# A change to a kernel

A Trainium2 kernel in raw Bass. Each change is traced through the code before it is run; then its result is given, and at the end why.

## The inputs

From the reference program:

~~~python
D_MODEL = 1024
BATCH = 1
SEQ = 512
DEPTH = 2
N_MIXERS = 2
POOL_WINDOWS = (2, 4, 8, 16)
N_POOL_GROUPS = len(POOL_WINDOWS)
POOL_GROUP_DIM = D_MODEL // N_POOL_GROUPS
HEAD_DIM = 64
N_HEADS = D_MODEL // HEAD_DIM
DIL_CONFIGS = ((128, 1), (512, 4), (2048, 16))
N_DIL_GROUPS = len(DIL_CONFIGS)
ATTN_WIDTH = N_HEADS * HEAD_DIM
QKV_WIDTH = N_DIL_GROUPS * 3 * ATTN_WIDTH
D_FF = 2816
MACARON_WEIGHT = 0.5
ALPHA = (2.0 * DEPTH) ** 0.25
BETA = (8.0 * DEPTH) ** -0.25
LN_EPS = 1e-5
MASK_VALUE = -1e30
RET_HEADS = 4
RET_DK = 64
RET_DV = 128
RET_CHUNK = 128
RET_THETA = 10000.0
DSA_HEADS = 8
DSA_KV_HEADS = 2
DSA_DH = 64
DSA_ROT = DSA_DH // 4
ROPE_THETA = 500000.0
IDX_HEADS = 4
IDX_DH = 64
IDX_ROT = IDX_DH // 4
TOPK_MAX = 256
Q_BLOCK = 128
GLA_HEADS = 4
GLA_DK = 64
GLA_DV = 128
GLA_RANK = 16
GLA_TAU = 16.0
GLA_CHUNK = 64
N_BRANCH = 3
RMS_EPS = 1e-6
RET_W = RET_HEADS * RET_DV
DSA_W = DSA_HEADS * DSA_DH
GLA_W = GLA_HEADS * GLA_DV
_drawn_inputs = setup_inputs
def setup_inputs(seed=0):
    out = dict(first_inputs(seed))
    for name, value in second_inputs(seed + 1).items():
        if name != "x":
            out[name + "_2"] = value
    return out
def setup_inputs(seed=0):
    import zlib
    import numpy as np
    out = dict(_drawn_inputs(seed))
    spreads = {}
    factors = {'pre_norm_2': 5.792,
     'post_norm_2': 8.0,
     'gla_w_lr_2': 8.0,
     'gla_b_lr_2': 49.888,
     'w_br_dsa_2': 4.236}
    for name, (base, spread) in spreads.items():
        noise = np.random.default_rng([zlib.crc32(name.encode()), seed]).standard_normal(out[name].shape)
        drawn = base * np.exp(spread * noise) if base else spread * noise
        out[name] = jnp.asarray(drawn.astype(out[name].dtype))
    for name, factor in factors.items():
        out[name] = (out[name] * factor).astype(out[name].dtype)
    return out
~~~

## The kernel

This version passes the check below. Parts that the changes do not touch are left out, as marked.

~~~python
from contextlib import ExitStack, contextmanager
import numpy as np
import concourse.bass as bass
from concourse import mybir
from concourse.alu_op_type import AluOpType as ALU
ACT = mybir.ActivationFunctionType
AX = mybir.AxisListType
F32 = mybir.dt.float32
F32R = mybir.dt.float32r
I32 = mybir.dt.int32
U8 = mybir.dt.uint8
P = 128
# ... lines 13 to 93 left out
        self.sem, self.made, self.rolled = sem, 0, None
    def now(self):
        return self.made if self.rolled is None else self.rolled + self.made
    def up(self, ins):
        ins.then_inc(self.sem, 1)
        self.made += 1
        return self.now()
@contextmanager
def rolled(eng, count, raised):
    with eng.Fori(0, count) as i:
        before = {}
# ... lines 105 to 110 left out
        assert s.made == made + per, (s.sem, s.made - made, per)
        s.made, s.rolled = made + per * count, outer
AHEAD = 5
LOG_EXP = "natural_log_exp_and_others"
PLAIN = 4
# ... lines 116 to 122 stand in the diff
WHOLE = KT - 2
TAIL = KT + 2
NORM = dict(zsum_ready=1, mean_ready=1, shifted=KT, tail_mm=2, sq_ready=TAIL, sums_ready=2, off_ready=2, off_squared=2, var_part=2, var_ready=2,
            logs=2, std_ready=2, centred=2 * KT, t_ready=2 * KT, x_ready=KT, xh_ready=2 * KT, acts=2 * KT)
POOL_ORDER = (1, 2, 3, 0)
POOL_TILES = tuple(2 * g + m for g in POOL_ORDER for m in range(2))
POOLED = dict(u_ready=KT, mixed=KT, mixed_hi=KT, mixed_lo=KT, y_full=KT, y_hi=KT, y_lo=KT, z_ready=KT + 2)
QUAD_PAIRS = 2 * 4
ATTN_PAIRS = QUADS * QUAD_PAIRS
ATTN = dict(scored=ATTN_PAIRS, near_done=ATTN_PAIRS, sc_ready=3 * ATTN_PAIRS, nbias=2 * ATTN_PAIRS, probs=2 * ATTN_PAIRS, normed=2 * ATTN_PAIRS,
# ... lines 133 to 144 left out
MIXER = dict(scored=DSA_PAIRS, sc_ready=DSA_PAIRS, nbias=DSA_PAIRS, probs=2 * DSA_PAIRS, normed=2 * DSA_PAIRS,
# ... lines 146 to 154 left out
class Stage:
    def __init__(self, kind, index, per, base, chunk0):
        self.kind, self.index, self.per, self.base, self.chunk0 = kind, index, per, base, chunk0
        self.index_in_kind = 0
    def at(self, name, n):
        return self.base.get(name, 0) + n
# ... lines 161 to 166 left out
PRIMED = dict(acc=4, w_lo=8, gate_act=2, hid=2, hid_lo=2, z_ready=4)
SIGNALS = ("acc w_hi w_lo gate_act hid hid_hi hid_lo z_ready zsum_ready mean_ready shifted tail_mm sums_ready off_ready off_squared var_ready logs centred sq_ready "
           "var_part std_ready t_ready x_ready xh_ready acts dve_step act_step "
           "u_ready y_mm mixed mixed_hi mixed_lo y_full y_hi y_lo "
           "scored near_done qk_low sc_ready nbias probs t_done pt_copied pv_done normed lin_ev o_hi o_lo "
# ... lines 172 to 178 stand in the diff
        self.plan(stages)
        sb = self.sb
        self.zero = sb("zero", [P, 1])
        self.ones = sb("ones", [P, P])
        self.eps = sb("eps", [P, 6])
# ... lines 184 to 193 left out
        sb("border", [P, (-(-(-nc.sbuf_base // 32) * 32) % LINE) // 4])
        self.x = sb("x", [P, KT, T])
        self.xh = sb("xh", [P, KT, T], F32R)
        with ExitStack() as own:
            self.squares = sb("squares", [P, KT, T], ctx=own)
# ... lines 199 to 206 stand in the diff
        self.zsum, self.std = self.stats[:, 0], self.stats[:, 1]
        self.ps = ctx.enter_context(nc.psum_tensor("ps", [P, 8, T], F32))
        sem = lambda n: ctx.enter_context(nc.semaphore(n))
        self.s = {n: Signal(sem(n)) for n in SIGNALS}
        for n, v in PRIMED.items():
# ... lines 212 to 223 left out
    def sb(self, name, shape, dt=F32, ctx=None):
        return (ctx or self.ctx).enter_context(self.nc.sbuf_tensor(name, shape, dt))
    def plan(self, stages):
        self.stages, self.segments, chunk = [], [], 0
        self.combined, self.after_combined = {}, set()
        base = dict(PRIMED)
        for kind, index in stages:
            per, segs = self.describe(kind)(index)
            self.stages.append(Stage(kind, index, per, dict(base), chunk))
            self.stages[-1].index_in_kind = sum(o.kind == kind for o in self.stages) - 1
            if self.seven(kind, index):
                for n in range(COMBINED):
                    self.combined[chunk + PLAIN + n] = (self.stages[-1], n)
# ... lines 237 to 248 left out
    def describe(self, kind):
        return dict(start=self.stage_start, ffn=self.stage_ffn, pool=self.stage_pool, attn=self.stage_attn,
                    mixer=self.stage_mixer, end=self.stage_end)[kind]
    def allocate(self):
        kinds = {s.kind for s in self.stages}
        self.mixes = "mixer" in kinds
        for kind, make in (("ffn", self.memory_ffn), ("pool", self.memory_pool), ("attn", self.memory_attn),
                           ("mixer", self.memory_mixer)):
            if kind in kinds:
                with ExitStack() as own:
# ... lines 259 to 265 left out
        out, at = [], 0
# ... lines 267 to 276 left out
    def each_chunk(self, eng, raised, body):
        for c0, count, loads in self.segments:
# ... lines 279 to 281 left out
            else:
                n = len(loads)
                with rolled(eng, count, {self.s[k]: n * per for k, per in raised.items()}) as i:
# ... lines 285 to 299 left out
    def pool_weights(self, pool):
        s = self.s
        pool.wait_ge(self.setup, 1)
        def split(c, turn, slot, parts, i):
            if isinstance(c, int) and c in self.combined:
                self.pool_units(pool, c)
                return
            n = sum(part[2] * part[4] for part in parts)
            raw, hi, lo = (b[:, slot, 0:n] for b in (self.w_raw, self.wh, self.wl))
            first = 0 if len(parts[0]) == 6 else parts[0][2] * parts[0][4]
            pool.wait_ge(self.landed[slot][0], turn * 16 + 16)
            pool.wait_ge(s["acc"].sem, 2 * c + (3 if isinstance(c, int) and c in self.after_combined else 2))
            parts = [slice(q * n // 4, (q + 1) * n // 4) for q in range(4)]
            zero, done = self.zero[:, 0:1].to_broadcast([P, n // 4]), []
            def high(q):
                if (q + 1) * n // 4 > first >= q * n // 4:
                    pool.wait_ge(self.landed[slot][1], turn * 16 + 16)
                done.append(s["w_hi"].up(pool.tensor_tensor(hi[:, parts[q]], raw[:, parts[q]], zero, ALU.subtract)))
            def low(q):
                pool.wait_ge(s["w_hi"].sem, done[q])
                s["w_lo"].up(pool.tensor_tensor(lo[:, parts[q]], raw[:, parts[q]], hi[:, parts[q]].bitcast(F32), ALU.subtract))
            high(0)
            for q in range(1, 4):
                high(q)
                low(q - 1)
            low(3)
        self.each_chunk(pool, dict(w_hi=4, w_lo=4), split)
    def acc(self, c, half):
        return PRIMED["acc"] + 2 * c + half + 1
    def wait_chunk(self, pe, c, quarter=3):
        pe.wait_ge(self.s["w_lo"].sem, PRIMED["w_lo"] + 4 * c + quarter + 1)
# ... lines 331 to 336 left out
    def product(self, pe, slot, k, width, c0, out, xs, start=True, stop=True, before=None, count=True, t0=0, order=None):
        xh, xl = xs
        order = order or range(k)
        for t in order:
# ... lines 341 to 343 left out
            for q, (a, b) in enumerate(((self.wh, xh), (self.wh, xl), (self.wl, xh))):
# ... lines 345 to 349 left out
    def x_tile(self, pe, st, later=0):
# ... lines 351 to 353 left out
    def stage_start(self, index):
        return dict(xh_ready=2 * KT, acts=KT), []
# ... lines 356 to 366 left out
    def wait_consts(self, eng):
        eng.wait_ge(self.consts_in, 16 * len(self.consts()))
    def act_start(self, act, st):
        act.sem_inc(self.s["gate_act"].sem, PRIMED["gate_act"])
        src = self.dram["x_t"].rearrange("(k p) t -> p k t", p=P)
# ... lines 372 to 392 left out
    def dve_start(self, dve, st):
        nc, s = self.nc, self.s
        for n in ("hid", "hid_lo", "z_ready"):
# ... lines 396 to 400 left out
        for k in range(KT):
            dve.wait_ge(s["xh_ready"].sem, st.at("xh_ready", 2 * k + 2))
            s["acts"].up(nc.vector.tensor_tensor(self.xl[:, k], self.ps[:, 4 + k % 4], self.xh[:, k].bitcast(F32), ALU.subtract))
# ... lines 404 to 410 left out
    def pe_begin(self, pe, st):
        s, start = self.s, self.stages[0]
        xh, xl = self.x_parts()
        for n in range(2):
            c = st.chunk0 + n
# ... lines 416 to 450 left out
    def pe_half_sums(self, pe, st, h, parts=(0, 1, 2)):
# ... lines 452 to 470 left out
    def pe_first(self, pe, st, residue=False):
        s, c = self.s, st.chunk0
        before = self.stages[self.stages.index(st) - 1]
# ... lines 474 to 476 left out
        for h in range(2):
            for step in range(2 * KT):
                for n in range(2):
# ... lines 480 to 489 left out
                    for m in range(2):
                        out = self.half(self.ps[:, 2 * n + m], h, residue)
                        w = slice(k * 256 + m * P, k * 256 + m * P + P)
                        for q, (a, b) in enumerate(((self.wh, xh), (self.wh, xl), (self.wl, xh))):
# ... lines 494 to 498 left out
    def pe_last(self, pe, st, chunks, xs, residue=False, sums=None):
        s = self.s
        xh, xl = xs
        at = 0
        sums = sums or self.pe_half_sums
        for n, (c, k, ready) in enumerate(chunks):
# ... lines 505 to 508 left out
            for m, h in (((0, 0), (1, 0), (0, 1), (1, 1)) if last else ((0, 0), (0, 1), (1, 0), (1, 1))):
# ... lines 510 to 512 left out
                for t in range(k):
# ... lines 514 to 516 left out
                    for q, (a, b) in enumerate(((self.wh, xh), (self.wh, xl), (self.wl, xh))):
# ... lines 518 to 527 left out
    def dve_norm_sums(self, dve, st, ev, out_done, residue=False):
# ... lines 529 to 661 left out
    def dve_norm(self, dve, st, tail):
# ... lines 663 to 665 left out
        def variance(h):
# ... lines 667 to 669 left out
            s["var_ready"].up(nc.vector.tensor_tensor(v, self.var(h), v, ALU.subtract))
        def centre(m, h):
# ... lines 672 to 674 left out
            s["centred"].up(nc.vector.tensor_tensor(x, x, self.off(h), ALU.subtract))
# ... lines 676 to 681 left out
        def low(m, h):
            if not splits:
                return
            dve.wait_ge(s["xh_ready"].sem, st.at("xh_ready", KT * h + m + 1))
            high, full, lo = self.split_views(st, m, h)
            s["acts"].up(nc.vector.scalar_tensor_tensor(lo, full, self.ln[:, 1, u, m:m + 1], high.bitcast(F32), ALU.add, ALU.subtract))
# ... lines 688 to 692 left out
        if splits:
            for m in range(KT):
# ... lines 695 to 697 left out
                if m:
                    low(m - 1, 0)
# ... lines 700 to 707 left out
            low(KT - 1, 0)
            for m in range(4, KT):
                centre(m, 1)
            for m in range(KT):
                scale(m, 1)
                if m:
                    low(m - 1, 1)
            low(KT - 1, 1)
# ... lines 716 to 746 left out
    def pe_entry(self, pe, st):
        s, c = self.s, st.chunk0
        before = self.stages[self.stages.index(st) - 1]
        for h in range(2):
# ... lines 751 to 761 left out
            for step in range(2 * KT):
                for n, width in ((0, 256), (1, P)):
# ... lines 764 to 768 left out
                    elif k == h == 0 and before.kind == "ffn":
# ... lines 770 to 773 left out
                    for m in range(width // P):
                        out = self.half(self.ps[:, self.IDX_K_BANK if n else m], h)
                        w = slice(k * width + m * P, k * width + m * P + P)
                        for q, (a, b) in enumerate(((self.wh, xh), (self.wh, xl), (self.wl, xh))):
# ... lines 778 to 792 left out
    def dve_entry_tiles(self, dve, st, h):
        nc, s, n = self.nc, self.s, st.index
        def low(m):
            dve.wait_ge(s["xh_ready"].sem, st.at("xh_ready", KT * h + m + 1))
            s["acts"].up(nc.vector.scalar_tensor_tensor(self.half(self.xl[:, m], h), self.half(self.mx_h[:, m], h), self.mod[:, n, m:m + 1],
                                                        self.half(self.xh[:, m], h).bitcast(F32), ALU.add, ALU.subtract))
        dve.wait_ge(s["e_std"].sem, st.at("e_std", h + 1))
        for m in range(KT):
            s["e_scaled"].up(nc.vector.scalar_tensor_tensor(self.half(self.mx_h[:, m], h), self.half(self.x[:, m], h), self.mod[:, n, KT + m:KT + m + 1],
                                                            self.entry_std(h), ALU.mult, ALU.mult))
            if m:
                low(m - 1)
        low(KT - 1)
# ... lines 806 to 810 left out
    def pe_exit_sums(self, pe, st, h, parts=(0, 1, 2)):
# ... lines 812 to 907 left out
    def stage_ffn(self, n):
# ... lines 909 to 917 left out
        norm = dict(NORM)
# ... lines 919 to 922 left out
        if self.seven("ffn", n):
# ... lines 924 to 930 left out
            return add(FFN, SEVEN, norm), [(1, pairs), (1, down)]
        return add(FFN, norm), [(FT // 2, pairs), (2, down)]
    def memory_ffn(self, own):
# ... lines 934 to 937 left out
        with ExitStack() as first:
            self.ada_raw = (self.sb("ada_raw", [P, 2, ADA_GROUP], F32, first), self.stats)
        self.tt_high = self.sb("tt_high", [P, 3, BLOCK, HALF], F32R, own)
        with ExitStack() as first:
            self.tt_full = self.sb("tt_full", [P, 3, BLOCK, HALF], F32, first)
        self.tt_low = self.sb("tt_low", [P, 3, BLOCK, HALF], F32R, own)
    def pe_ffn(self, pe, st):
        s, c0, ps = self.s, st.chunk0, self.ps
# ... lines 946 to 949 left out
        else:
            with rolled(pe, FT // 2 - 1, {s["acc"]: 4}) as i:
                for part, (c, freed) in enumerate(((c0 + 2, "gate_act"), (c0 + 3, "hid_lo"))):
                    for m in range(2):
                        pe.wait_ge(s[freed].sem, st.at(freed, m + 1) + 2 * i)
# ... lines 955 to 958 left out
        def ready(k):
            return lambda: pe.wait_ge(s["hid_lo"].sem, st.at("hid_lo", k))
# ... lines 961 to 983 left out
    def act_ffn(self, act, st):
        nc, s, c0 = self.nc, self.s, st.chunk0
# ... lines 986 to 992 left out
        with rolled(act, FT // 2, {s["gate_act"]: 2, s["hid_hi"]: 2}) as i:
            if ada:
                self.act_ada(act, i, (2, 3))
            for m in range(2):
                act.wait_ge(s["acc"].sem, self.acc(c0, m) + 4 * i)
                act.wait_ge(s["hid"].sem, st.at("hid", m - 1) + 2 * i)
                s["gate_act"].up(nc.scalar.activation(self.sg[:, m], self.ps[:, m], ACT.Silu))
# ... lines 1000 to 1013 left out
    def dve_ffn(self, dve, st):
        nc, s, c0 = self.nc, self.s, st.chunk0
# ... lines 1016 to 1037 left out
    def dve_hidden(self, dve, st, ada):
        nc, s, c0 = self.nc, self.s, st.chunk0
        with rolled(dve, FT // 2, {s["hid"]: 2, s["hid_lo"]: 2, **({s["ada_mul"]: KT, s["ada_turned"]: 2} if ada else {})}) as i:
            if ada:
                self.dve_ada_sum(dve, i)
            for m in range(2):
                dve.wait_ge(s["acc"].sem, self.acc(c0 + 1, m) + 4 * i)
                dve.wait_ge(s["gate_act"].sem, st.at("gate_act", m + 1) + 2 * i)
                product = self.ps[:, 2 + m]
                t = s["hid"].up(nc.vector.tensor_tensor(product, self.sg[:, m], product, ALU.mult))
                dve.wait_ge(s["hid"].sem, t)
                dve.wait_ge(s["hid_hi"].sem, st.at("hid_hi", m + 1) + 2 * i)
                s["hid_lo"].up(nc.vector.tensor_tensor(self.hid_l[:, 2 * i + m], product, self.hid_h[:, 2 * i + m].bitcast(F32), ALU.subtract))
# ... lines 1051 to 1056 stand in the diff
    def raw_block(self, c, i, j):
        return self.w_raw[:, c % 2].rearrange("p (j k i n) -> p j i k n", j=2, k=BLOCK, i=2)[:, j, i]
    def wait_landed(self, eng, c, part):
        eng.wait_ge(self.landed[c % 2][part], c // 2 * 16 + 16)
    def wait_units_free(self, eng, st, n, u):
        c = st.chunk0 + PLAIN + n
        if u >= 4:
            eng.wait_ge(self.s["acc"].sem, self.acc(c - 1, 1))
        else:
            eng.wait_ge(self.s["acc"].sem, self.acc(c - 1, 0) if n else self.acc(c - 2, 1))
    def t_full(self, name):
        if name == "T4":
            return self.sq[:].rearrange("p a (b t) -> p (a b) t", b=2)
        return self.tt_full[:, self.SUMS.index(name)]
    def t_parts(self, name):
        if name == "T4":
            return self.xh[:, 0:BLOCK, HALF:T], self.xl[:, 0:BLOCK, HALF:T]
# ... lines 1074 to 1084 stand in the diff
        s, c0 = self.s, st.chunk0
        for part in range(2):
            c = c0 + 2 + part
            for m in range(2):
                if part:
                    pe.wait_ge(s["gate_act"].sem, st.at("gate_act", m + 1))
                self.product(pe, c % 2, KT, 256, m * P, self.ps[:, (4, 0)[part] + m], self.x_parts(),
                             before=self.arrival(pe, c, KT) if m == 0 else None)
        for n in range(COMBINED):
            self.pe_products(pe, st, n)
        pe.wait_ge(s["gate_act"].sem, st.at("gate_act", FT))
    def pe_multiply(self, st, u, region, xs, first):
        hi, lo = self.unit(self.wh, st, u), self.unit(self.wl, st, u)
        xh, xl = xs
        for k in range(BLOCK):
            for q, (a, b) in enumerate(((hi, xh), (hi, xl), (lo, xh))):
                mm = self.nc.tensor.matmul(region, a[:, k], b[:, k], start=first and k == 0 and q == 0, stop=k == BLOCK - 1 and q == 2,
                                           skip_group_check=not first)
        return mm
    def pe_products(self, pe, st, n):
        s, c, bank = self.s, st.chunk0 + PLAIN + n, self.first_bank(n)
        ra, rc, rd, rb = (self.ps[:, bank + b, 0:HALF] for b in range(4))
        i = (PLAIN + n) // 2
        if n % 2:
            pe.wait_ge(s["hid_lo"].sem, st.at("hid_lo", 2 * i))
        else:
            pe.wait_ge(s["gate_act"].sem, st.at("gate_act", 2 * i))
        self.wait_chunk(pe, c, 0)
        s["multiplied"].up(self.pe_multiply(st, 0, ra, self.x_block(0, 0), True))
        pe.wait_ge(s["unit_lo"].sem, st.at("unit_lo", 3 * n + 1))
        if n == 0:
            pe.wait_ge(s["t_low"].sem, st.at("t_low", 3))
# ... lines 1117 to 1133 stand in the diff
        if i < 2:
            return self.ps[:, ((0, 2), (4, 0))[i][part] + m], (lambda a: a)
        bank = self.first_bank(part) + 2 * m
        return self.ps[:, bank:bank + 2, 0:HALF], (lambda a: a.rearrange("p (h t) -> p h t", h=2))
    def wait_tile(self, eng, st, i, part, m):
        if i < 2:
            eng.wait_ge(self.s["acc"].sem, self.acc(st.chunk0 + 2 * i + part, m))
        else:
            eng.wait_ge(self.s["joined"].sem, st.at("joined", 5 * (2 * i + part - PLAIN) + 5))
    def act_silu(self, act, st, i):
        s = self.s
        for m in range(2):
# ... lines 1146 to 1148 left out
            s["gate_act"].up(self.nc.scalar.activation(view(self.sg[:, m]), gate, ACT.Silu))
# ... lines 1150 to 1155 left out
    def dve_hidden_product(self, dve, st, i):
        s = self.s
        for m in range(2):
            up, view = self.hidden_views(i, 1, m)
            self.wait_tile(dve, st, i, 1, m)
            dve.wait_ge(s["gate_act"].sem, st.at("gate_act", 2 * i + m + 1))
            s["hid"].up(self.nc.vector.tensor_tensor(up, view(self.sg[:, m]), up, ALU.mult))
    def dve_hidden_low(self, dve, st, i):
        s = self.s
        for m in range(2):
            product, view = self.hidden_views(i, 1, m)
            dve.wait_ge(s["hid_hi"].sem, st.at("hid_hi", 2 * i + m + 1))
            s["hid_lo"].up(self.nc.vector.tensor_tensor(view(self.hid_l[:, 2 * i + m]), product, view(self.hid_h[:, 2 * i + m].bitcast(F32)), ALU.subtract))
    def act_units(self, act, st, n, units):
        s, c = self.s, st.chunk0 + PLAIN + n
        for u in units:
            if u == 0:
# ... lines 1173 to 1188 stand in the diff
        act.wait_ge(s["t_full"].sem, st.at("t_full", n + 1))
        if name == "T4":
            act.wait_ge(s["acc"].sem, self.acc(st.chunk0 + PLAIN - 1, 1))
        s["t_hi"].up(self.nc.scalar.activation(self.t_parts(name)[0], self.t_full(name), ACT.Copy))
    def act_seven(self, act, st):
        self.act_complete(act, st)
        for n, name in enumerate(self.SUMS):
            self.act_t_high(act, st, n, name)
# ... lines 1197 to 1216 stand in the diff
        dve.wait_ge(s["x_ready"].sem, st.at("x_ready", KT))
        s["t_full"].up(v.tensor_tensor(self.t_full("T1"), x(0, 1), x(0, 0), ALU.subtract))
        s["t_full"].up(v.tensor_tensor(self.t_full("T3"), x(1, 1), x(0, 1), ALU.subtract))
        dve.wait_ge(s["t_full"].sem, st.at("t_full", 1))
        s["t_full"].up(v.tensor_tensor(self.t_full("T2"), x(1, 1), self.t_full("T1"), ALU.subtract))
        dve.wait_ge(s["t_full"].sem, st.at("t_full", 3))
        s["t_full"].up(v.tensor_tensor(self.t_full("T4"), x(1, 0), self.t_full("T2"), ALU.subtract))
    def dve_t_low(self, dve, st, n, name):
        s = self.s
        dve.wait_ge(s["t_hi"].sem, st.at("t_hi", n + 1))
        if name == "T2":
# ... lines 1228 to 1253 stand in the diff
        s = self.s
        act.wait_ge(s["multiplied"].sem, st.at("multiplied", 5 * n + 1))
        if n > 1:
            act.wait_ge(s["joined"].sem, st.at("joined", 5 * n - 5))
        s["first_out"].up(self.nc.scalar.activation(self.partial(n, 0), self.ps[:, self.first_bank(n), 0:HALF], ACT.Copy))
    def dve_join(self, dve, st, n, step):
        s, v, c, bank = self.s, self.nc.vector, st.chunk0 + PLAIN + n, self.first_bank(n)
        ra, rc, rd, rb = (self.ps[:, bank + b, 0:HALF] for b in range(4))
        u2, u3 = self.partial(n, 0), self.partial(n, 1)
        done = lambda k: st.at("multiplied", 5 * n + k)
        if step == 0:
            dve.wait_ge(s["multiplied"].sem, done(2))
            dve.wait_ge(s["first_out"].sem, st.at("first_out", n + 1))
            ins = v.tensor_tensor(u2, u2, rb, ALU.add)
        elif step == 1:
            dve.wait_ge(s["multiplied"].sem, done(3))
            dve.wait_ge(s["joined"].sem, st.at("joined", 5 * n + 1))
            ins = v.tensor_tensor(u3, u2, rd, ALU.add)
        elif step == 2:
            dve.wait_ge(s["acc"].sem, self.acc(c, 0))
            dve.wait_ge(s["joined"].sem, st.at("joined", 5 * n + 2))
            ins = v.tensor_tensor(rb, u3, rc, ALU.add)
        elif step == 3:
            dve.wait_ge(s["multiplied"].sem, done(5))
            ins = v.tensor_tensor(rd, u2, rd, ALU.add)
        else:
            dve.wait_ge(s["acc"].sem, self.acc(c, 1))
            ins = v.tensor_tensor(rc, u2, rc, ALU.add)
        s["joined"].up(ins)
    def dve_seven(self, dve, st):
        self.dve_sums(dve, st)
        for n, name in enumerate(self.SUMS):
# ... lines 1286 to 1319 stand in the diff
        return {"ffn": [(0, 1), (2, 1), (3, 1), (5, 1)], "pool": [(1, 0)], "attn": [(4, 0)]}[kind][n]
    def dve_then(self, dve, ins):
        dve.wait_ge(self.s["dve_step"].sem, self.s["dve_step"].up(ins))
    def act_then(self, act, ins):
        act.wait_ge(self.s["act_step"].sem, self.s["act_step"].up(ins))
    def out_chunks(self, w):
        return (2, [self.halves(w, 0, KT, (256 * mp, 512), 256) for mp in range(2)])
    def pe_out(self, pe, st, c1, xs, before=None, residue=False, begun=0, first=0):
# ... lines 1328 to 1353 left out
    def wait_group(self, eng, st, j):
        if j < GROUPS - 1:
            eng.wait_ge(self.s["y_mm"].sem, 2 * j + 2)
        else:
            eng.wait_ge(self.s["acc"].sem, self.acc(st.chunk0 + GROUPS, 1))
    def pe_pool(self, pe, st):
        s, ps = self.s, self.ps
        self.pe_first(pe, st)
        for j in range(2, GROUPS):
            c = st.chunk0 + j
# ... lines 1364 to 1366 left out
        c = st.chunk0 + GROUPS
# ... lines 1368 to 1376 left out
        c1, ys = st.chunk0 + GROUPS + 1, ((lambda t: self.y_h[:, t]), (lambda t: self.y_l[:, t]))
# ... lines 1378 to 1385 left out
        self.pe_out(pe, st, c1, ys, first=1)
    def act_pool(self, act, st):
        nc, s, ps = self.nc, self.s, self.ps
        act.dma_start(self.edges[:], self.dram["const_edges"].rearrange("a (g e t) -> a g e t", g=GROUPS, e=2)
                      .to_broadcast([P, GROUPS, 2, PAD])).then_inc(self.tables_in, 16)
        def move(j):
            for m in range(2):
                act.wait_ge(s["acc"].sem, self.acc(st.chunk0 + j, m))
# ... lines 1394 to 1420 left out
    def dve_pool(self, dve, st):
        nc, s, ps = self.nc, self.s, self.ps
# ... lines 1423 to 1426 left out
        def windows(j):
# ... lines 1428 to 1439 left out
            for m in range(2):
                u = ps[:, 2 * j + m]
                s["mixed"].up(nc.vector.scalar_tensor_tensor(u, src[:, m, PAD:PAD + T], 0.5 ** (g + 1), u, ALU.mult, ALU.subtract))
        def low(j):
            for m in range(2):
                n = POOL_TILES[2 * j + m]
                dve.wait_ge(s["mixed_hi"].sem, st.at("mixed_hi", 2 * j + m + 1))
                s["mixed_lo"].up(nc.vector.tensor_tensor(self.y_l[:, n], ps[:, 2 * j + m], self.y_h[:, n].bitcast(F32), ALU.subtract))
        def scaled_low(j):
            for m in range(2):
                n = POOL_TILES[2 * j + m]
                dve.wait_ge(s["y_hi"].sem, st.at("y_hi", 2 * j + m + 1))
                s["y_lo"].up(nc.vector.tensor_tensor(self.y_l[:, n], ps[:, 2 * j + m], self.y_h[:, n].bitcast(F32), ALU.subtract))
        for j in range(GROUPS):
# ... lines 1454 to 1456 left out
            low(j)
        for j in range(1, GROUPS):
            scaled_low(j)
        c1 = st.chunk0 + GROUPS + 1
# ... lines 1461 to 1471 left out
        sb = self.sb
# ... lines 1473 to 1506 left out
        nc, s, ps = self.nc, self.s, self.ps
        quad, tile, r = self.attn_pair(i)
        own = slice(r * P, (r + 1) * P)
# ... lines 1510 to 1529 left out
        nc, s, ps = self.nc, self.s, self.ps
# ... lines 1531 to 1539 left out
        nc, s, ps = self.nc, self.s, self.ps
# ... lines 1541 to 1558 left out
        src = self.ps[:, self.TURNED:self.TURNED + 2, 0:6 * 64].rearrange("p h (n q) -> p h n q", q=64)
# ... lines 1560 to 1605 left out
    def pe_attn_half(self, pe, st, tile, j, m):
        s = self.s
        c, n = st.chunk0 + self.tile_chunk(tile) + j, 2 * (self.tile_chunk(tile) + j) + m
# ... lines 1609 to 1622 left out
        for r in (2 * m, 2 * m + 1):
            out = self.ps[:, m, (r % 2) * 256:(r % 2) * 256 + 256]
            for t in range(KT):
# ... lines 1626 to 1628 left out
                for q, (x, b) in enumerate(((xh, self.wh), (xh, self.wl), (xl, self.wh))):
# ... lines 1630 to 1634 left out
    def pe_attn_project(self, pe, st, tile, first=0):
# ... lines 1636 to 1638 left out
    def pe_attn_begin_out(self, pe, st):
        s, c = self.s, st.chunk0 + 9 * QUADS
# ... lines 1641 to 1657 left out
    def pe_attn(self, pe, st):
# ... lines 1659 to 1690 left out
        c1 = st.chunk0 + 9 * QUADS
        self.pe_out(pe, st, c1, self.heads_out(), before=lambda t: pe.wait_ge(s["o_lo"].sem, st.at("o_lo", t + 1)), residue=True, begun=KT - 1)
    def act_attn_half(self, act, st, tile, j, m):
        s = self.s
        c, at = self.tile_chunk(tile) + j, tile % 2
        src = self.ps[:, self.attn_bank(tile, j, m)]
        act.wait_ge(s["acc"].sem, self.acc(st.chunk0 + c, m))
# ... lines 1698 to 1701 left out
        elif j == 3:
# ... lines 1703 to 1733 left out
    def dve_attn_o_lo(self, dve, st, n):
        s = self.s
        dve.wait_ge(s["o_hi"].sem, st.at("o_hi", n + 1))
        s["o_lo"].up(self.nc.vector.tensor_tensor(self.at_ol[:, n], self.ps[:, self.OUT], self.at_oh[:, n].bitcast(F32), ALU.subtract))
    def dve_attn_qk_low(self, dve, st, tile, parts=(0, 1)):
        s = self.s
        for m in parts:
            dve.wait_ge(s["lin_ev"].sem, st.at("lin_ev", 2 * self.tile_chunk(tile) + m + 1))
            low, high = self.at_qk0_l[:, m, tile % 2], self.at_qk0[:, m, tile % 2]
            s["qk_low"].up(self.nc.vector.scalar_tensor_tensor(low, self.ps[:, m], 1.0 if m else self.Q_SCALE, high.bitcast(F32), ALU.mult, ALU.subtract))
# ... lines 1744 to 1749 left out
    def dve_attn(self, dve, st):
        nc, s, ps = self.nc, self.s, self.ps
# ... lines 1752 to 1776 left out
        c1 = st.chunk0 + 9 * QUADS
# ... lines 1778 to 1784 left out
    def tables_of(stage):
# ... lines 1786 to 1789 left out
        return dict(pool=1, attn=3).get(stage.kind, 0)
# ... lines 1791 to 1849 left out
    def stage_mixer(self, n):
        d = self.dram
        w = d["w_in_2"][n]
        col = dict(idx_q=IDX_Q, dsa_q0=DSA_Q, dsa_q1=DSA_Q + 256, dsa_kv=DSA_KV, dsa_g0=DSA_G, dsa_g1=DSA_G + 256,
                   ret_q=RET_Q, ret_k=RET_K, ret_v0=RET_V, ret_v1=RET_V + 256, ret_g0=RET_G, ret_g1=RET_G + 256,
                   gla_q=GLA_Q, gla_k=GLA_K, gla_v0=GLA_V, gla_v1=GLA_V + 256, gla_g0=GLA_G, gla_g1=GLA_G + 256)
        branch = dict(mix_ret=d["w_br_ret_2"][n], mix_dsa=d["w_br_dsa_2"][n], mix_gla=d["w_br_gla_2"][n])
        merge = {name: MERGE + b * D for b, name in enumerate(("mix_ret", "mix_dsa", "mix_gla"))}
        loads, self.mixer_chunk = [], {}
        for name in MIXER_ORDER:
# ... lines 1860 to 1862 left out
            elif name == "idx_k":
                loads.append(self.beside(w, ((IDX_K, LOW_AT), (GLA_A, P - LOW_AT))))
            elif name == "out":
                loads += [self.halves(d["w_out_2"][n], 0, KT, (256 * mp, 0), 256) for mp in range(4)]
            elif name == "mix_gla":
# ... lines 1868 to 1870 left out
            elif name != "lr":
# ... lines 1872 to 1874 left out
        sb = self.sb
# ... lines 1876 to 1888 left out
        def at(name, slot, shape, dt=F32):
            return self.nc.alloc_sbuf_tensor_at(name, shape, dt, offset=base + slot * T * 4)
# ... lines 1891 to 1899 left out
        self.st = at("st_a", 28, [P, 2, T]), at("st_b", 36, [P, 2, T])
# ... lines 1901 to 1914 left out
    def chunk_of(self, st, name, at=0):
        return st.chunk0 + self.mixer_chunk[name] + at
# ... lines 1917 to 1921 left out
    def piece(self, slot, stride, c0, out, xs, ks, first=True, last=True):
        xh, xl = xs
        for t in ks:
            w = slice(t * stride + c0, t * stride + c0 + P)
            for q, (a, b) in enumerate(((self.wh, xh), (self.wh, xl), (self.wl, xh))):
# ... lines 1927 to 1930 left out
    def pe_fill(self, pe, st):
        for name in FILL:
            if name in ("mix_ret", "mix_dsa"):
                yield from self.pe_mix_pieces(pe, st, name)
            elif name == "lr":
                self.pe_low_rank(pe, st)
            elif name in ("ret_v0", "ret_v1", "gla_v0", "gla_v1"):
# ... lines 1938 to 1940 left out
    def pe_project_pieces(self, pe, st, name, at=0, before=None):
# ... lines 1942 to 1951 left out
    def pe_value_pieces(self, pe, st, name):
# ... lines 1953 to 1955 left out
        for m in range(2):
            self.wait_bank(pe, st, self.lin(name) + m)
            for r in (2 * m, 2 * m + 1):
                out = self.ps[:, m, (r % 2) * 256:(r % 2) * 256 + 256]
                for t in range(KT):
                    w = slice(t * 256, t * 256 + 256)
                    for q, (x, b) in enumerate(((xh, self.wh), (xh, self.wl), (xl, self.wh))):
# ... lines 1963 to 1992 left out
    def pe_project(self, pe, st, name, mp=0, at=0, before=None, halves=(0, 1), between=None):
# ... lines 1994 to 2000 left out
    def act_fill(self, act, st):
        turn = None
        for name in FILL:
# ... lines 2004 to 2009 left out
            elif name == "lr":
# ... lines 2011 to 2019 left out
    def act_evict(self, act, st, name, m):
        s, ps = self.s, self.ps[:, m]
# ... lines 2022 to 2028 left out
        elif name in ("gla_g0", "gla_g1"):
# ... lines 2030 to 2032 left out
        elif what == "g":
            dst, func = (self.rg if b == "ret" else self.dg)[:, q], ACT.Silu
        elif name == "dsa_kv":
            dst = (self.dk, self.dvt)[m][:]
        elif b == "dsa":
            dst, scale = self.dq[:, q], self.Q_SCALE
        elif b == "idx":
            dst = self.iq[:, m]
        else:
# ... lines 2042 to 2044 left out
            dst = dict(ret_q=self.rq, ret_k=self.rk, gla_q=self.gq, gla_k=self.gk)[name][:, m]
# ... lines 2046 to 2067 left out
    def dve_fill(self, dve, st):
        for name in FILL[FILL.index("gla_k"):]:
# ... lines 2070 to 2075 left out
            elif name in ("gla_g0", "gla_g1"):
# ... lines 2077 to 2084 left out
            elif name != "lr":
# ... lines 2086 to 2102 left out
    def rope_tile(self, name):
        where = dict(iq=(self.iq, 1, "idx_q"), dq=(self.dq, 1, "dsa_q0"), rq=(self.rq, 0, "ret_q"), rk=(self.rk, 0, "ret_k"))
# ... lines 2105 to 2110 left out
    ROPE_SLOT = dict(rq0=28, rq1=29, rk0=36, rk1=37, dq0=38, dq1=39, dq2=40, dq3=41, dk=42)
    ROPE_TILES = dict(ret_q=("rq0", "rq1"), ret_k=("rk0", "rk1"), dsa_q0=("dq0", "dq1"), dsa_q1=("dq2", "dq3"), dsa_kv=("dk", None))
# ... lines 2113 to 2126 left out
        src, table, half = self.rope_tile(name)
# ... lines 2128 to 2151 left out
        src = ang
# ... lines 2153 to 2162 left out
        for dst, src in ((self.sg[:, 0].bitcast(I32), d["positions_2"].to_broadcast([P, T])), (self.freq[:, 0:1], d["const_freq_ret"]),
                         (self.freq[:, 1:2], d["const_freq_dsa"])):
# ... lines 2165 to 2186 left out
        both = self.ps[:, 6:8, 0:width]
# ... lines 2188 to 2191 left out
        width, at = (qt + 1) * P, self.SCORE_AT[qt]
# ... lines 2193 to 2240 left out
    def pe_pair_out(self, pe, st, i):
# ... lines 2242 to 2247 left out
        elif p == 0:
# ... lines 2249 to 2297 left out
    def act_branch_hi(self, act, st, n):
# ... lines 2299 to 2301 left out
        elif n < 8:
# ... lines 2303 to 2308 left out
    def dve_branch_lo(self, dve, st, n):
        s = self.s
        dve.wait_ge(s["br_hi"].sem, st.at("br_hi", n + 1))
        s["br_lo"].up(self.nc.vector.tensor_tensor(self.br_l[:, n % 4], self.branch_tile(n), self.br_h[:, n % 4].bitcast(F32), ALU.subtract))
# ... lines 2313 to 2397 left out
        nc, s, ps = self.nc, self.s, self.ps
# ... lines 2399 to 2412 left out
        for n, (j, i, w, at) in enumerate(todo):
# ... lines 2414 to 2431 left out
        for odd, src in ((1, self.gf[:]), (0, self.gr[:])):
# ... lines 2433 to 2447 left out
    def dve_decays(self, dve, st, tt):
        v, s = self.nc.vector, self.s
        dve.wait_ge(s["la_parts"].sem, st.at("la_parts", tt + 1))
        self.dve_then(dve, v.scalar_tensor_tensor(self.gf[:], self.z1 if tt else self.gf[:], 0.0, self.la_part, ALU.min, ALU.subtract))
# ... lines 2452 to 2465 left out
        for odd, src in ((1, self.gq[:, tt]), (0, self.gk[:, tt])):
# ... lines 2467 to 2479 left out
        nc, s, ps = self.nc, self.s, self.ps
# ... lines 2481 to 2496 left out
        s, ps = self.s, self.ps
# ... lines 2498 to 2575 left out
        s, ps, name = self.s, self.ps, "mix_gla"
# ... lines 2577 to 2599 left out
        for dst, src in ((self.swap[:], d["const_swap_dsa"]), (self.causal[:], d["const_causal"]),
                         (self.masks[:], d["const_level_masks"].rearrange("p (l t) -> p l t", l=8))):
            act.dma_start(dst, src).then_inc(self.tables_in, 16)
    def act_mixer(self, act, st):
        nc, s, ps = self.nc, self.s, self.ps
# ... lines 2605 to 2705 left out
    def dve_last_low(self, dve, st, m):
        s = self.s
        dve.wait_ge(s["xh_ready"].sem, st.at("xh_ready", 2 * KT + m + 1))
        s["acts"].up(self.nc.vector.tensor_tensor(self.xl[:, m], self.ps[:, self.last_bank(m)], self.xh[:, m].bitcast(F32), ALU.subtract))
    def dve_mixer(self, dve, st):
        nc, s, ps = self.nc, self.s, self.ps
# ... lines 2712 to 2818 left out
        for st in self.stages:
# ... lines 2820 to 2889 left out
~~~

## The check

Each version is built for the chip and then run in the instruction-level simulator with its race detector on. The run must end, and the outputs must be finite and agree with the reference within bounds. A version can fail by a data race, a semaphore race, a deadlock, NaN or inf, wrong values, a read of memory that it has not written, or a refusal by the build. The simulator fills memory that was never written with NaN and refuses most reads of bytes that still belong to an earlier tile.

## Change 1, to the kernel above

~~~diff
--- before.py
+++ after.py
@@ -116,7 +116,7 @@
 BLOCK = KT // 2
 UNITS = 7
 COMBINED = FT - PLAIN
-SEVEN = dict(t_full=4, t_hi=4, t_low=4, blended=4 * COMBINED, unit_hi=UNITS * COMBINED, unit_lo=3 * COMBINED,
+SEVEN = dict(t_full=4, t_hi=4, t_low=4, summed=COMBINED, blended=3 * COMBINED, unit_hi=UNITS * COMBINED, unit_lo=3 * COMBINED,
              multiplied=5 * COMBINED, joined=5 * COMBINED, first_out=COMBINED)
 FFN = dict(gate_act=FT, hid=FT, hid_hi=FT, hid_lo=FT, z_ready=KT + 2)
 HALF = T // 2
@@ -172,7 +172,7 @@
            "rot rope_done angles waves idx_mm idx_relu idx_acc kd_ready ikd_ready br_full br_hi br_lo "
            "ret_mm st_ready head_done hsq hvar hstd lr_mm la_parts la_ready ex_ready qk_ready lvl_mm lvl_cp "
            "e_sq e_var e_root e_std e_scaled o_ev o_sq o_add o_sum o_var o_root o_std o_scaled x_out ada_mul ada_turned ada_mm ada_out mod_ready la_next so_cp ga_ready dv_turned dv_ready dsa_out g_done og_done "
-           "t_full t_hi t_low blended unit_hi unit_lo multiplied joined first_out").split()
+           "t_full t_hi t_low summed blended unit_hi unit_lo multiplied joined first_out").split()
 class Kernel:
     def __init__(self, nc, dram, stages, ctx):
         self.nc, self.dram, self.ctx = nc, dram, ctx
@@ -199,8 +199,6 @@
         self.xl = sb("xl", [P, KT, T], F32R)
         self.w_raw = sb("w_raw", [P, 2, 8 * 256])
         self.wh = sb("wh", [P, 2, 8 * 256], F32R)
-        with ExitStack() as own:
-            self.w_sum = sb("w_sum", [P, 2, 8 * 256], ctx=own)
         self.wl = sb("wl", [P, 2, 8 * 256], F32R)
         self.sq = sb("sq", [P, 2, T])
         self.stats = sb("stats", [P, 2, T])
@@ -1051,6 +1049,11 @@
             if ada:
                 self.dve_ada_turn(dve, i, 7)
     SUMS = ("T1", "T3", "T2")
+    HIGHS = (0, 3, 1, 2, 4, 6, 5)
+    def wait_unit_high(self, eng, st, n, u):
+        eng.wait_ge(self.s["unit_hi"].sem, st.at("unit_hi", UNITS * n + self.HIGHS.index(u) + 1))
+    def blended(self, n, u):
+        return self.ps[:, self.first_bank(n) + {1: 3, 2: 2, 6: 1}[u]].rearrange("p (k n) -> p k n", k=BLOCK)
     def unit(self, store, st, u):
         slot = (st.chunk0 + (u >= 4)) % 2
         return store[:, slot, (u % 4) * BLOCK * P:(u % 4 + 1) * BLOCK * P].rearrange("p (k n) -> p k n", k=BLOCK)
@@ -1074,11 +1077,25 @@
         return self.tt_high[:, self.SUMS.index(name)], self.tt_low[:, self.SUMS.index(name)]
     def x_block(self, j, h):
         return tuple(a[:, BLOCK * j:BLOCK * (j + 1), HALF * h:HALF * (h + 1)] for a in (self.xh, self.xl))
+    def pool_sum(self, pool, st, n):
+        c = st.chunk0 + PLAIN + n
+        self.wait_landed(pool, c, 0)
+        self.wait_landed(pool, c, 1)
+        self.s["summed"].up(pool.tensor_tensor(self.raw_block(c, 1, 0), self.raw_block(c, 1, 0), self.raw_block(c, 1, 1), ALU.add))
     def pool_units(self, pool, c):
         s, (st, n) = self.s, self.combined[c]
-        for u, src in ((0, self.raw_block(c, 0, 0)), (4, self.raw_block(c, 0, 1)), (5, self.raw_block(c, 1, 1)), (6, self.raw_block(c, 1, 0))):
-            pool.wait_ge(s["unit_hi"].sem, st.at("unit_hi", UNITS * n + u + 1))
+        def low(u, src):
+            self.wait_unit_high(pool, st, n, u)
             s["w_lo"].up(pool.tensor_tensor(self.unit(self.wl, st, u), src, self.unit(self.wh, st, u).bitcast(F32), ALU.subtract))
+        if n == 0:
+            self.pool_sum(pool, st, 0)
+        low(0, self.raw_block(c, 0, 0))
+        low(3, self.raw_block(c, 1, 0))
+        if n + 1 < COMBINED:
+            self.pool_sum(pool, st, n + 1)
+        low(4, self.raw_block(c, 0, 1))
+        pool.wait_ge(s["blended"].sem, st.at("blended", 3 * n + 3))
+        low(5, self.raw_block(c, 1, 1))
     def first_bank(self, n):
         return 0 if n % 2 else 4
     def pe_seven(self, pe, st):
@@ -1117,17 +1134,17 @@
         s["multiplied"].up(self.pe_multiply(st, 1, rb, self.t_parts("T2"), True))
         pe.wait_ge(s["unit_lo"].sem, st.at("unit_lo", 3 * n + 2))
         s["multiplied"].up(self.pe_multiply(st, 2, rd, self.t_parts("T3"), True))
+        self.wait_chunk(pe, c, 1)
         pe.wait_ge(s["unit_lo"].sem, st.at("unit_lo", 3 * n + 3))
         s["acc"].up(self.pe_multiply(st, 3, rc, self.t_parts("T1"), True))
-        self.wait_chunk(pe, c, 1)
+        self.wait_chunk(pe, c, 2)
         pe.wait_ge(s["joined"].sem, st.at("joined", 5 * n + 1))
         s["multiplied"].up(self.pe_multiply(st, 4, ra, self.x_block(1, 0), False))
-        self.wait_chunk(pe, c, 2)
+        self.wait_chunk(pe, c, 3)
         pe.wait_ge(s["joined"].sem, st.at("joined", 5 * n + 2))
         if n == 0:
             pe.wait_ge(s["t_low"].sem, st.at("t_low", 4))
         s["multiplied"].up(self.pe_multiply(st, 5, rd, self.t_parts("T4"), False))
-        self.wait_chunk(pe, c, 3)
         pe.wait_ge(s["joined"].sem, st.at("joined", 5 * n + 3))
         s["acc"].up(self.pe_multiply(st, 6, rc, self.x_block(1, 1), False))
     def hidden_views(self, i, part, m):
@@ -1173,16 +1190,19 @@
                 self.wait_units_free(act, st, n, 0)
                 self.wait_landed(act, c, 0)
                 src = self.raw_block(c, 0, 0)
-            elif u < 4:
-                act.wait_ge(s["blended"].sem, st.at("blended", 4 * n + (2, 3, 1)[u - 1]))
-                src = self.unit(self.w_sum, st, u)
+            elif u == 3:
+                act.wait_ge(s["summed"].sem, st.at("summed", n + 1))
+                src = self.raw_block(c, 1, 0)
+            elif u in (1, 2):
+                act.wait_ge(s["blended"].sem, st.at("blended", 3 * n + u))
+                src = self.blended(n, u)
             elif u < 6:
                 self.wait_units_free(act, st, n, u)
                 self.wait_landed(act, c, 1)
                 src = self.raw_block(c, u - 4, 1)
             else:
-                act.wait_ge(s["blended"].sem, st.at("blended", 4 * n + 4))
-                src = self.raw_block(c, 1, 0)
+                act.wait_ge(s["blended"].sem, st.at("blended", 3 * n + 3))
+                src = self.blended(n, 6)
             s["unit_hi"].up(self.nc.scalar.activation(self.unit(self.wh, st, u), src, ACT.Copy))
     def act_t_high(self, act, st, n, name):
         s = self.s
@@ -1197,20 +1217,23 @@
         self.act_silu(act, st, 0)
         self.act_hidden_high(act, st, 0)
         self.act_silu(act, st, 1)
-        self.act_units(act, st, 0, range(4))
+        self.act_units(act, st, 0, self.HIGHS[:4])
         self.act_t_high(act, st, 3, "T4")
-        self.act_units(act, st, 0, range(4, UNITS))
+        self.act_units(act, st, 0, self.HIGHS[4:])
         self.act_first_out(act, st, 0)
         self.act_hidden_high(act, st, 1)
         for n in range(COMBINED):
-            if n + 1 < COMBINED:
-                self.act_units(act, st, n + 1, range(UNITS))
+            more = n + 1 < COMBINED
+            if more:
+                self.act_units(act, st, n + 1, self.HIGHS[:6])
                 self.act_first_out(act, st, n + 1)
             i = (PLAIN + n) // 2
             if n % 2:
                 self.act_hidden_high(act, st, i)
             else:
                 self.act_silu(act, st, i)
+            if more:
+                self.act_units(act, st, n + 1, self.HIGHS[6:])
     def dve_sums(self, dve, st):
         s, v = self.s, self.nc.vector
         x = lambda j, h: self.x[:, BLOCK * j:BLOCK * (j + 1), HALF * h:HALF * (h + 1)]
@@ -1228,26 +1251,22 @@
             dve.wait_ge(s["t_full"].sem, st.at("t_full", 4))
         hi, lo = self.t_parts(name)
         s["t_low"].up(self.nc.vector.tensor_tensor(lo, self.t_full(name), hi.bitcast(F32), ALU.subtract))
-    def dve_blend(self, dve, st, n):
-        s, v, c = self.s, self.nc.vector, st.chunk0 + PLAIN + n
-        s1, s2, s3 = (self.unit(self.w_sum, st, u) for u in (3, 1, 2))
-        self.wait_units_free(dve, st, n, 0)
-        self.wait_landed(dve, c, 0)
-        self.wait_landed(dve, c, 1)
-        s["blended"].up(v.tensor_tensor(s1, self.raw_block(c, 1, 0), self.raw_block(c, 1, 1), ALU.add))
-        dve.wait_ge(s["blended"].sem, st.at("blended", 4 * n + 1))
-        s["blended"].up(v.tensor_tensor(s2, s1, self.raw_block(c, 0, 0), ALU.subtract))
-        s["blended"].up(v.tensor_tensor(s3, self.raw_block(c, 0, 0), self.raw_block(c, 1, 0), ALU.subtract))
-    def dve_blend_last(self, dve, st, n):
+    def dve_blend(self, dve, st, n, u):
         s, c = self.s, st.chunk0 + PLAIN + n
-        s2 = self.unit(self.w_sum, st, 1)
-        dve.wait_ge(s["blended"].sem, st.at("blended", 4 * n + 3))
-        s["blended"].up(self.nc.vector.tensor_tensor(self.raw_block(c, 1, 0), self.raw_block(c, 0, 1), s2, ALU.subtract))
+        i = (PLAIN + n) // 2
+        if u == 1:
+            freed = "hid_lo" if n % 2 else "gate_act"
+            dve.wait_ge(s[freed].sem, st.at(freed, 2 * i))
+            dve.wait_ge(s["summed"].sem, st.at("summed", n + 1))
+            one, two = self.raw_block(c, 1, 0), self.raw_block(c, 0, 0)
+        else:
+            dve.wait_ge(s["blended"].sem, st.at("blended", 3 * n + 1))
+            one, two = self.raw_block(c, 1 if u == 2 else 0, 1), self.blended(n, 1)
+        s["blended"].up(self.nc.vector.tensor_tensor(self.blended(n, u), one, two, ALU.subtract))
     def dve_unit_low(self, dve, st, n, u):
         s = self.s
-        dve.wait_ge(s["unit_hi"].sem, st.at("unit_hi", UNITS * n + u + 1))
-        dve.wait_ge(s["blended"].sem, st.at("blended", 4 * n + 4))
-        s["unit_lo"].up(self.nc.vector.tensor_tensor(self.unit(self.wl, st, u), self.unit(self.w_sum, st, u), self.unit(self.wh, st, u).bitcast(F32), ALU.subtract))
+        self.wait_unit_high(dve, st, n, u)
+        s["unit_lo"].up(self.nc.vector.tensor_tensor(self.unit(self.wl, st, u), self.blended(n, u), self.unit(self.wh, st, u).bitcast(F32), ALU.subtract))
     def partial(self, n, which):
         return self.stats[:].rearrange("p a (b t) -> p (a b) t", b=2)[:, 2 * (n % 2) + which]
     def act_first_out(self, act, st, n):
@@ -1286,34 +1305,37 @@
             self.dve_t_low(dve, st, n, name)
         self.dve_hidden_product(dve, st, 0)
         self.dve_hidden_low(dve, st, 0)
-        self.dve_blend(dve, st, 0)
-        self.dve_blend_last(dve, st, 0)
-        for u in (1, 2, 3):
+        for u in (1, 2, 6):
+            self.dve_blend(dve, st, 0, u)
+        for u in (1, 2):
             self.dve_unit_low(dve, st, 0, u)
         self.dve_t_low(dve, st, 3, "T4")
         self.dve_hidden_product(dve, st, 1)
+        self.dve_unit_low(dve, st, 0, 6)
         pending = 1
         for n in range(COMBINED):
             more = n + 1 < COMBINED
             self.dve_join(dve, st, n, 0)
-            self.dve_join(dve, st, n, 1)
             if pending is not None:
                 self.dve_hidden_low(dve, st, pending)
                 pending = None
+            self.dve_join(dve, st, n, 1)
             if more:
-                self.dve_blend(dve, st, n + 1)
+                self.dve_blend(dve, st, n + 1, 1)
             self.dve_join(dve, st, n, 2)
             if more:
-                self.dve_blend_last(dve, st, n + 1)
+                self.dve_blend(dve, st, n + 1, 2)
+                self.dve_blend(dve, st, n + 1, 6)
                 self.dve_unit_low(dve, st, n + 1, 1)
             self.dve_join(dve, st, n, 3)
             if more:
                 self.dve_unit_low(dve, st, n + 1, 2)
-                self.dve_unit_low(dve, st, n + 1, 3)
             self.dve_join(dve, st, n, 4)
             if n % 2:
                 pending = (PLAIN + n) // 2
                 self.dve_hidden_product(dve, st, pending)
+            if more:
+                self.dve_unit_low(dve, st, n + 1, 6)
         self.dve_hidden_low(dve, st, pending)
     @staticmethod
     def ln_of(kind, n):
~~~

### Trace

1. The hunks in order.
 - `SEVEN`: adds `summed=COMBINED`, and `blended` becomes 3 per chunk.
 - `SIGNALS`: adds `summed`.
 - `w_sum`, whose own stack closed before `wl` was made, goes.
 - `HIGHS`, `wait_unit_high` and `blended(n, u)` are new. The last is a whole PSUM bank: first_bank + 3, 2, 1 for units 1, 2, 6.
 - Pool: `pool_sum` writes raw(1,0) in place, and lows are 0, 3, 4, 5.
 - PE: the `wait_chunk` quarters move to units 3, 4, 5.
 - ACT: new sources and order 0,3,1,2,4,6,5, with unit 5 issued late.
 - DVE: `dve_blend` goes per unit into PSUM, lows are 1, 2, 6, and `dve_hidden_low` precedes join 1.

2. Counts. FT = 2816/128 = 22, so COMBINED = 18. `summed`: one before n=0, then one per n+1 < 18, total 18. `blended`: 3 for n=0 plus 17·3 = 54. `unit_hi`: 4+3 for n=0, then 6+1, total 126. `unit_lo` 54. `w_lo` 4 per chunk. All equal the table.

3. Space. The old `w_sum` shared the start address of `wl`, as its stack was closed first. Removing it moves nothing. Its remaining printed uses are all replaced.

4. Algebra. Raw(1,0) becomes S1 = A21+A22. Unit 1 is S1−A11 = S2. Unit 2 is now `raw_block(c,1,1)` − S2 = A22−A21−A22+A11 = A11−A21, the old S3. Unit 6 is `raw_block(c,0,1)` − S2, as before. Unit 3 reads the summed raw(1,0). Only the fp32 rounding of unit 2 differs, by a few last bits.

5. Operands. Blend 1 has two SBUF inputs; blends 2 and 6 and the lows have one PSUM and one SBUF input, within VectorE's limit of one PSUM tensor (the Trainium skill, "PSUM — Partial Sum Buffer"). PSUM writes are fp32. Shapes are [128,4,128] on both sides, and 4·128 = 512 fills exactly one bank. Pool touches only SBUF.

6. Are the PSUM banks free when blended? n=0 uses banks 7, 6, 5. The wait is `gate_act` 4, so silu(1) has read banks 4 and 5. Earlier users of 6 and 7 lie before this stage's x values in printed dependencies; their exact lines are left out. n=1 uses banks 3, 2, 1: `hid_lo` 4. Up tile 0 was in 2,3 and up tile 1 in 0,1, and both lows are done. n=2: `gate_act` 6, silu(2), which itself waits `joined` 5 of n=0. n=3: `hid_lo` 6, hidden_low(2), issued earlier in that same DVE iteration. n=17: i=10, `hid_lo` 20, hidden_low(9) issued in iteration 16. These hold.

7. Does PE overwrite blended data too early? Multiply 1 writes bank+3 after `unit_lo` 3n+1. That low waited ACT's unit 1 high, and on DVE it follows blends 2 and 6, which read bank+3. Multiply 2 writes bank+2 after 3n+2. Multiply 3 writes bank+1 after 3n+3, the low of unit 6. This wait now stands before multiply 3 in place of the old unit 3 low, and unit 3's low is covered by `wait_chunk(pe, c, 1)`. Multiplies 1 to 3 open with start=True, so DVE's data is not accumulated. Multiply 0 touches bank+0 only.

8. Low halves on PE. Pool's order 0,3,4,5 matches quarters 0,1,2,3 before units 0,3,4,5. Unit 6 is covered by `unit_lo` 3n+3, waited earlier in the PE queue. Right.

9. Are `wh` and `wl` free? Unit 0 on ACT waits acc(c−1,0), and units 3,1,2 follow in ACT's strict FIFO. Unit 4 waits acc(c−1,1), with 6 and 5 after it. Every low waits its high. For n=0 the waits are acc(c0+2,1) and acc(c0+3,1), the last users of the two slots. The removed DVE wait on units-free is thus reached through `unit_hi`.

10. Raw lifetime. `pool_sum` waits both landed parts. Raw(1,0) is next read by ACT unit 3 and DVE blend 1, both on `summed`, and by Pool's low(3) after that high. Does the fourth `w_lo` still imply every raw reader? It waits `blended` 3n+3 and unit 5's high at position 7, the last, so ACT and DVE reads are finished. The loader's wait is left out; printed code used `w_lo` completion the same way only if the loader does, and the implied set has not shrunk.

11. Does the schedule cycle at n=0? ACT: silu 1, highs 0,3,1,2. DVE's blends need `gate_act` 4 and `summed` 1, both reachable. T4's high waits acc(c0+3,1). Highs 4,6,5 follow, and DVE's low 6 comes after hidden_product(1), which needs only acc and `gate_act`. first_out(0) needs multiply 0 and w_lo quarter 0. hidden_high(1) needs `hid` 4, already issued. DVE join 0 then hidden_low(1) runs.

12. n=0 to n=1. Pool's sum(1) stands before low(4) and needs chunk c0+5 landed, in the slot of c0+3, which Pool has finished. DVE blend(1,1), join 2 on acc(c,0), blends 2 and 6, low 1: ACT high (1,0) needs acc(c,0), met. Join 3 needs multiply 5, joined 2 and w_lo quarter 3, where unit 5 of n=0 was issued in the prologue. Join 4, then low(1,6): ACT unit 4 needs acc(c,1), given by multiply 6 after joined 3. first_out(1), silu(2) on joined 5, then high(1,5).

13. Middle. At n=1, blend(2,1) waits silu(2), which precedes high(1,5) and needs nothing of n=1 but multiply 0. High(2,4) needs acc of n=1, half 1, which needs low(1,5), whose high came earlier on ACT. high(2,5) follows hidden_high(2), which needs product(2), after join(1,4) on DVE. At n=2, hidden_low(2) precedes join 1, and hidden_high(2) follows first_out(2), which needs only multiply 0 of n=2 on `gate_act` 6. No cycle. At n=17 no blends are issued and hidden_low(10) closes the queue.

14. Is any bank shared by two engines at once? After `blended` 3n+1, ACT reads bank+3 for unit 1's high while DVE reads the same bank for blends 2 and 6. Nothing orders those reads. The PSUM page says reads against reads collide on the chip. The bytes are only read, so no data race on bytes exists. Whether the simulator's detector counts such a pair is not shown.

15. Weighing. Counts, algebra, slot reuse and queue order close. The riskiest new access is PE's overwrite of the blended banks, closed by `pe.wait_ge(s["unit_lo"].sem, st.at("unit_lo", 3 * n + 3))` and its two companions. The open risk is the read-read bank sharing of step 14, which would appear as B. The forecast is a pass, with that reserve.

Verdict before the run: it passes the check (chance of passing: 73 in 100).

### Result

The version failed with a data race.

~~~text
PsumBankConflict: PSUM bank conflict (core 0): Activation READ(ps) and the earlier DVE READ(ps) both use PSUM bank 7, partitions 0-31, and nothing orders them: the earlier instruction is DVE instruction #397 and engine Activation is only synchronized with DVE instructions through #395.
Prior Instruction I-30137 : DVE TensorTensor wait:S[blended]>=1 out=[dt.float32@ps_set+2560:[[4096, 128], [1, 512]]] in=[dt.float32@w_raw_set+3072:[[4096, 128], [256, 4], [1, 128]], dt.float32@ps_set+3584:[[4096, 128], [1, 512]]] op=AluOpType.subtract  update:S[blended]++1
Current Instruction I-25995 : ACT Activation wait:S[blended]>=1 out=[dt.float32r@wh_set+2560:[[4096, 128], [1, 512]]] in=[dt.float32@ps_set+3584:[[4096, 128], [1, 512]], 0, 1, 0] func=ActivationFunctionType.Copy  update:S[unit_hi]++1
~~~

## Trying a fix

Step 14 found it: Activation's high of unit 1 reads bank 7 with `blended` at 1, ordered only behind DVE #395, while #397, the subtraction into bank 5 for unit 6, reads bank 7 too. Both later blends must finish before that high.

~~~diff
--- before.py
+++ after.py
@@ -1195,5 +1195,5 @@
                 src = self.raw_block(c, 1, 0)
             elif u in (1, 2):
-                act.wait_ge(s["blended"].sem, st.at("blended", 3 * n + u))
+                act.wait_ge(s["blended"].sem, st.at("blended", 3 * n + 3))
                 src = self.blended(n, u)
             elif u < 6:
~~~

At `3 * n + 3` every blend reading bank+3 is finished, and DVE's next read there, the low of unit 1, already waits for that high. Banks +2 and +1 have no other DVE reader. No count or space changes. The new wait closes no cycle: blends 2 and 6 follow join 2 and precede that low, and join 2 needs nothing later on ACT. A fault resting on left-out lines is the remaining risk; a pass is likely. Chance of passing: 88 in 100.

The patched version passed the check.

The run confirms the order in the simulator; it was not run on a chip. The patch cures the fault and gives up the overlap of unit 1's high with blends 2 and 6, and that of unit 2's high with blend 6. The rule asks only for an order, so holding blends 2 and 6 behind unit 1's high would have met it too. Unit 2 needed no higher count, but it follows unit 1 on ACT anyway. The forecast's "Banks +2 and +1 have no other DVE reader" is false: `dve_join` reads `rd` and `rc` there, after PE's multiplies, which wait for the lows. Its "blends 2 and 6 follow join 2" holds only from n = 1 on; for n = 0 `dve_seven` issues them before any join, and they need only `summed` and a `gate_act` count raised earlier on ACT, so there is no cycle there either.

## Why change 1 failed

The deciding rule is on the PSUM page of the Trainium skill: two engines may not access one bank and quadrant at once, and a ScalarE read against a VectorE read counts. Neither a writer nor a shared byte is needed for that.

Before the change the blend of unit 1 lay in `w_sum`, in SBUF, so these reads shared no PSUM bank.

A chip would be harmed when the reads overlap: the page gives a collision error and, mostly, wrong data for the readers.

The trace in hindsight. Step 14 found the real pair and then let it go. It wrote "Nothing orders those reads" and cited the page on read-read collisions, yet set against that "no data race on bytes exists". That replaced the rule on banks with a rule on bytes. Doubt about the detector was no ground for a pass: the cited rule covers reads against reads, and the check fails a version by a data race. Step 15 then ranked the pair as an open risk beneath a pass.

The printed lines sufficed: ACT waits `3 * n + u` with u = 1, while the `else` branch of `dve_blend` waits for `3 * n + 1` and reads the same bank.

Step 15 also named PE's overwrite as the riskiest access, which was closed, in place of the unclosed shared read.

Step 13 is also wrong in two places that did not decide the result. `act_first_out` at n = 2 needs more than multiply 0, since it also waits for `joined` 5, though silu(2) has already waited for that. In ACT's queue silu(2) stands behind six highs of n = 1, which need `summed` and `blended` of n = 1, so it does not need "nothing of n=1 but multiply 0".

To carry over. When an intermediate moves from SBUF to PSUM, list every engine that accesses each bank and quadrant and require an ordering between accesses on different engines, reads against reads included, because ScalarE and VectorE reads of one bank and quadrant collide when they overlap.
